# A change to a kernel

A Trainium2 kernel in Tile for eight cores. Each change is traced through the code before it is run; then its result is given, and at the end why.

## The inputs

From the reference program:

~~~python
D_MODEL = 1024
BATCH = 1
SEQ = 512
DEPTH = 1
CHUNK = 64
N_META = 16
LEAD = CHUNK - N_META
Q_BLOCK = 128
FOX_HEADS = 8
FOX_HEAD_DIM = 64
FOX_WIDTH = FOX_HEADS * FOX_HEAD_DIM
GDN_HEADS = 8
GDN_KEY_DIM = 128
GDN_VAL_DIM = 128
GDN_K_WIDTH = GDN_HEADS * GDN_KEY_DIM
GDN_V_WIDTH = GDN_HEADS * GDN_VAL_DIM
GDN_CONV_CH = 2 * GDN_K_WIDTH + GDN_V_WIDTH
CONV_WIDTH = 4
D_FF = ((8 * D_MODEL + 3 * 256 - 1) // (3 * 256)) * 256
IN_SPLIT_SIZES = (FOX_WIDTH, FOX_WIDTH, FOX_WIDTH, FOX_HEADS,
                  GDN_K_WIDTH, GDN_K_WIDTH, GDN_V_WIDTH,
                  GDN_HEADS, GDN_HEADS, GDN_V_WIDTH,
                  D_MODEL, D_MODEL)
IN_WIDTH = sum(IN_SPLIT_SIZES)
ALPHA = (2.0 * DEPTH) ** 0.25
BETA = (8.0 * DEPTH) ** -0.25
LN_EPS = 1e-5
NORM_EPS = 1e-6
kernel_name = 'hybrid_fox_gdn_deepnorm_block'
_drawn_inputs = setup_float32
def setup_float32(seed: int = 0) -> dict:
    key = jax.random.key(0)
    ks = jax.random.split(key, 20)
    def nrm(k, shape, scale):
        return jax.random.normal(k, shape, jnp.float32) * scale
    dt = jnp.exp(jax.random.uniform(ks[8], (DEPTH, GDN_HEADS), jnp.float32,
                                    minval=float(np.log(1e-3)), maxval=float(np.log(1e-1))))
    return {
        'x': nrm(ks[0], (BATCH, SEQ, D_MODEL), 1.0),
        'meta_tokens': nrm(ks[1], (N_META, D_MODEL), 1.0),
        'ln_in_g': 1.0 + nrm(ks[2], (D_MODEL,), 0.02),
        'ln_in_b': nrm(ks[3], (D_MODEL,), 0.02),
        'w_in': nrm(ks[4], (DEPTH, D_MODEL, IN_WIDTH), D_MODEL ** -0.5),
        'b_f': 3.0 + nrm(ks[5], (DEPTH, FOX_HEADS), 0.1),
        'conv_w': nrm(ks[6], (DEPTH, CONV_WIDTH, GDN_CONV_CH), CONV_WIDTH ** -0.5),
        'a_log': jnp.log(jax.random.uniform(ks[7], (DEPTH, GDN_HEADS), jnp.float32, minval=1.0, maxval=16.0)),
        'dt_bias': dt + jnp.log(-jnp.expm1(-dt)),
        'gdn_norm_w': 1.0 + nrm(ks[9], (DEPTH, GDN_VAL_DIM), 0.02),
        'w_out_a': nrm(ks[10], (DEPTH, FOX_WIDTH, D_MODEL), FOX_WIDTH ** -0.5),
        'w_out_b': nrm(ks[11], (DEPTH, GDN_V_WIDTH, D_MODEL), GDN_V_WIDTH ** -0.5),
        'w_o': nrm(ks[12], (DEPTH, D_MODEL, D_MODEL), D_MODEL ** -0.5 * BETA),
        'ln1_g': 1.0 + nrm(ks[13], (DEPTH, D_MODEL), 0.02),
        'ln1_b': nrm(ks[14], (DEPTH, D_MODEL), 0.02),
        'w_gate': nrm(ks[15], (DEPTH, D_MODEL, D_FF), D_MODEL ** -0.5),
        'w_up': nrm(ks[16], (DEPTH, D_MODEL, D_FF), D_MODEL ** -0.5),
        'w_down': nrm(ks[17], (DEPTH, D_FF, D_MODEL), D_FF ** -0.5 * BETA),
        'ln2_g': 1.0 + nrm(ks[18], (DEPTH, D_MODEL), 0.02),
        'ln2_b': nrm(ks[19], (DEPTH, D_MODEL), 0.02),
    }
def setup_float32(seed=0):
    import zlib
    import numpy as np
    out = dict(_drawn_inputs(seed))
    spreads = {}
    factors = {'b_f': 64.0,
     'gdn_norm_w': 24.609,
     'ln1_b': 2.744,
     'ln2_g': 24.606,
     'ln2_b': 24.093,
     'w_out_a': 5.759}
    for name, (base, spread) in spreads.items():
        noise = np.random.default_rng([zlib.crc32(name.encode()), seed]).standard_normal(out[name].shape)
        drawn = base * np.exp(spread * noise) if base else spread * noise
        out[name] = __import__('jax').numpy.asarray(drawn.astype(out[name].dtype))
    for name, factor in factors.items():
        out[name] = (out[name] * factor).astype(out[name].dtype)
    return out
def setup_inputs():
    return {k: jnp.asarray(v).astype(jnp.bfloat16) for k, v in setup_float32(0).items()}
~~~

## The kernel

This version passes the check below. Parts that the changes do not touch are left out, as marked.

~~~python
import numpy as np
import ml_dtypes
import concourse.bass as bass
from concourse import mybir
BF = mybir.dt.bfloat16
F32 = mybir.dt.float32
AF = mybir.ActivationFunctionType
OP = mybir.AluOpType
AX = mybir.AxisListType
ALPHA = 2.0 ** 0.25
LN_EPS = 1e-5
NORM_EPS = 1e-6
LN2 = float(np.log(2.0))
D = 1024
DFF = 2816
COL = dict(qa=0, ka=512, va=1024, fa=1536, gb=1544, ab=4616, bb=4624, zb=4632, ga=5656, gbt=6680)
GROUPS = [(0, 3, 112, 384), (3, 5, 384, 640)]
FB = [(0, 128), (128, 128), (256, 96)]
C8 = ("core_a", "core_b", "hbm")
def input_shard_spec():
    return {"w_gate": (None, None, C8), "w_up": (None, None, C8), "w_down": (None, C8, None)}
def _consts():
    p = np.arange(128)
    ident = np.eye(128)
    lstrict = (p[:, None] > p[None, :]).astype(np.float64)
    j = p[:, None]
    i = p[None, :]
    m_d = ((i > j) & (i // 16 == j // 16)).astype(np.float64)
    m_o = ((i > j) & (i // 16 != j // 16)).astype(np.float64)
    neg = np.where(i > j, -1e30, 0.0)
    ones = np.ones((128, 128))
    uext = (p[:, None] <= np.arange(640)[None, :]).astype(np.float64)
    return np.concatenate([ident, lstrict, m_d, m_o, neg, ones, uext], axis=1)
def kernel(tc, ins, outs):
    nc = tc.nc
# ... lines 36 to 47 left out
    with es:
        cp = es.enter_context(tc.tile_pool(name="cp", bufs=1))
        sp = es.enter_context(tc.tile_pool(name="sp", bufs=1))
        pp = es.enter_context(tc.tile_pool(name="pp", bufs=2, space=bass.MemoryType.PSUM))
        pb = es.enter_context(tc.tile_pool(name="pb", bufs=1, space=bass.MemoryType.PSUM))
        def S(name, shape, dt=BF, bufs=None, tag=None):
            return sp.tile(shape, dt, name=name, tag=tag or name, **({} if bufs is None else dict(bufs=bufs)))
        def PS(shape, dt=F32, q="M"):
            return pp.tile(shape, dt, name="ps" + q, tag=q, bufs=1 if q in "MG" else 2)
        xt = [S(f"x{c}", [128, 1024]) for c in range(5)]
        cst = cp.tile([128, cst_np.shape[1]], BF, name="cst")
        hnT = S("hnT", [128, 8, 640])
        nhalf = cp.tile([128, 8], F32, name="nhalf")
        idpad = cp.tile([128, 512], BF, name="idpad")
        v.memset(idpad[:, 128:512], 0.0)
        v.memset(xt[0][96:112, :], 0.0)
        v.memset(nhalf[:], -0.5)
        epsc = cp.tile([128, 3], F32, name="epsc")
# ... lines 66 to 68 left out
        def loadx(eng, c):
            eng.dma_start(out=xt[c][:], in_=ins["x"][0, 128 * (c - 1):128 * c, :])
# ... lines 71 to 82 left out
        rows = cp.tile([28, 128], BF, name="rows")
        gp.memset(qT[64:128, :], 0.0)
        gp.memset(kT[64:128, :], 0.0)
        for n, nm in enumerate(("ln_in_g", "ln_in_b")):
            gp.dma_start(out=rows[8 * n:8 * n + 8, :], in_=ins[nm][:].rearrange("(k p) -> k p", p=128))
        for t in cv + P2:
            gp.memset(t[:, 0:112], 0.0)
        ident = cst[:, 0:128]
        gp.tensor_copy(out=idpad[:, 0:128], in_=ident)
        lstrict = cst[:, 128:256]
        m_d = cst[:, 256:384]
# ... lines 94 to 97 left out
        def warm(n, after=None, w=384):
            pw = pb.tile([128, 1024], F32, name="pw", tag="big")
            with tc.issue_after(after) if after is not None else contextlib.nullcontext():
                for _ in range(n):
                    r = pe.matmul(pw[:, 0:w], idpad[:, 128:256], idpad[:, 128:128 + w], start=True, stop=True)
            return r.ins
        pid_sy = sy.partition_id()
        for jj in range(3):
            sy.dma_start(out=rows[16 + 4 * jj:20 + 4 * jj, :],
                         in_=ins["conv_w"][0, :, 1024 * jj:1024 * jj + 1024][:, bass.ds(pid_sy * 128, 128)])
        wfab = cp.tile([128, 8, 3], BF, name="wfab")
        par = cp.tile([128, 3], BF, name="par")
        wqkv = cp.tile([128, 8, 384], BF, name="wqkv", tag="wqkv")
        def wslice(col, width, pid):
            return w_in[:, COL[col]:COL[col] + 8 * width][:, bass.ds(pid * width, width)].rearrange("(k p) c -> p k c", p=128)
        def load_qkv(jj):
            sy.dma_start(out=wqkv[:, :, 128 * jj:128 * jj + 128],
                         in_=w_in[:, 1544 + 1024 * jj:2568 + 1024 * jj][:, bass.ds(pid_sy * 128, 128)].rearrange("(k p) c -> p k c", p=128))
        load_qkv(1)
        for n, nm in enumerate(("fa", "ab", "bb")):
            sy.dma_start(out=wfab[:, :, n:n + 1],
                         in_=w_in[:, COL[nm]:COL[nm] + 8][:, bass.ds(pid_sy, 1)].rearrange("(k p) c -> p k c", p=128))
        for n, nm in enumerate(("b_f", "dt_bias", "a_log")):
            sy.dma_start(out=par[:, n:n + 1], in_=ins[nm][:, bass.ds(pid_sy, 1)].partition_broadcast(128).rearrange("p a b -> p (a b)"))
        load_qkv(2)
        load_qkv(0)
        sy.dma_start(out=cst[:, 128:768], in_=cst_d[:, 128:768])
        sy.dma_start(out=cst[:, 768:1408], in_=cst_d[:, 768:1408])
        wvz = cp.tile([128, 8, 192], BF, name="wvz", tag="wvz")
        sy.dma_start(out=wvz[:, :, 64:192], in_=wslice("zb", 128, pid_sy))
        sy.dma_start(out=wvz[:, :, 0:64], in_=wslice("va", 64, pid_sy))
        wqk = cp.tile([128, 8, 128], BF, name="wqk", tag="wqk")
        sy.dma_start(out=wqk[:, :, 0:64], in_=wslice("qa", 64, pid_sy))
        sy.dma_start(out=wqk[:, :, 64:128], in_=wslice("ka", 64, pid_sy))
        gnw = cp.tile([128, 128], BF, name="gnw")
        sy.dma_start(out=gnw[:], in_=ins["gdn_norm_w"][0:1, :].partition_broadcast(128).rearrange("p a b -> p (a b)"))
        def wchunk(nm, view, shape, tag=None, bufs=1):
            t = cp.tile([128] + list(shape), BF, name="w_" + nm, tag=tag or "w_" + nm, bufs=bufs)
            sy.dma_start(out=t[:], in_=view)
            return t
        def rowsw(ap, r0, n):
            return ap[r0:r0 + n * 128, :].rearrange("(k p) c -> p k c", p=128)
        def gate_chunk(n):
            return wchunk(f"g{n}", w_in[:, COL["ga"] + 512 * n:COL["ga"] + 512 * n + 512].rearrange("(k p) c -> p k c", p=128), (8, 512), tag=f"wgate{n}")
        wgate = [gate_chunk(n) for n in range(4)]
        woa = wchunk("oa", rowsw(ins["w_out_a"][0], 0, 4), (4, 1024))
        wob = cp.tile([128, 8, 1024], BF, name="wob", tag="wob")
        for n in range(2):
            sy.dma_start(out=wob[:, 4 * n:4 * n + 4, :], in_=rowsw(ins["w_out_b"][0], 512 * n, 4))
        wgu = cp.tile([128, 8, 704], BF, name="wgu")
        sy.dma_start(out=wgu[:, :, 0:352], in_=ins["w_gate"][0].rearrange("(k p) c -> p k c", p=128))
        sy.dma_start(out=wgu[:, :, 352:704], in_=ins["w_up"][0].rearrange("(k p) c -> p k c", p=128))
        wd = cp.tile([128, 3, 1024], BF, name="wd")
        sy.dma_start(out=wd[:, 0:2, :], in_=ins["w_down"][0][0:256, :].rearrange("(k p) c -> p k c", p=128))
        sy.dma_start(out=wd[0:96, 2, :], in_=ins["w_down"][0][256:352, :])
        gb1 = cp.tile([128, 2, 8], BF, name="gb1")
        for n, nm in enumerate(("ln1_g", "ln1_b")):
            sy.dma_start(out=gb1[:, n, :], in_=ins[nm][:].rearrange("a (k p) -> p (a k)", p=128))
        avg = cp.tile([128, 256], F32, name="avg")
        sy.dma_start(out=avg[:], in_=avg_d[:, :])
        ln2g = cp.tile([128, 256], BF, name="ln2g")
        ln2b = cp.tile([128, 256], BF, name="ln2b")
        for t, nm in ((ln2g, "ln2_g"), (ln2b, "ln2_b")):
            for h in range(4):
                sy.dma_start(out=t[32 * h:32 * h + 32, :],
                             in_=ins[nm][0:1, 256 * h:256 * h + 256].partition_broadcast(32).rearrange("p a b -> p (a b)"))
        mvs = [S(f"mv{c}", [128, 5], F32) for c in range(5)]
        def stats(c):
            r0 = 96 if c == 0 else 0
            m = mvs[c][r0:128, :]
            x = xt[c][r0:128, :]
            if c in (0, 4):
                junk = S("junk", [128, 1024], tag="sg0")
                s.activation(out=junk[r0:128, :], in_=x, func=AF.Copy, scale=-1.0 / 1024.0, accum_out=m[:, 4:5])
                s.activation(out=junk[r0:128, :], in_=x, func=AF.Square, bias=m[:, 4:5], accum_out=m[:, 1:2])
                return
            st = S(f"st{c}", [128, 2, 6], F32)
            for hh in range(2):
                v.bn_stats(out=st[r0:128, hh, :], in_=x[:, 512 * hh:512 * hh + 512])
            v.bn_aggr(out=m[:, 0:2], in_=st[r0:128].rearrange("p a b -> p (a b)"))
            v.tensor_scalar(out=m[:, 2:3], in0=m[:, 1:2], scalar1=LN_EPS, scalar2=None, op0=OP.add)
            return gp.tensor_tensor(out=m[:, 3:4], in0=m[:, 2:3], in1=nhalf[:, 0:1], op=OP.pow)
        def norm(c):
            r0 = 96 if c == 0 else 0
            m = mvs[c][r0:128, :]
            x = xt[c][r0:128, :]
            if c in (0, 4):
                v.tensor_scalar(out=x, in0=x, scalar1=m[:, 4:5], scalar2=m[:, 3:4], op0=OP.add, op1=OP.mult)
            else:
                v.tensor_scalar(out=x, in0=x, scalar1=m[:, 0:1], scalar2=m[:, 3:4], op0=OP.subtract, op1=OP.mult)
        def to_feature_major(gi, k):
            t0, t1, c0, c1 = GROUPS[gi]
            pst = PS([128, 384], BF, q="BMBG"[k % 4])
            for c in range(t0, t1):
                r0 = 96 if c == 0 else 0
                pe.transpose(pst[:, 128 * (c - t0) + r0:128 * (c - t0) + 128], xt[c][r0:128, 128 * k:128 * k + 128], ident[r0:128, r0:128])
            src = pst[:, c0 - 128 * t0:c1 - 128 * t0]
            if k in ((0, 2, 3, 5, 6), (1, 4, 7))[gi]:
                s.activation(out=hnT[:, k, c0:c1], in_=src, func=AF.Identity, scale=rc[:, k:k + 1], bias=rc[:, 8 + k:9 + k])
            else:
                v.tensor_scalar(out=hnT[:, k, c0:c1], in0=src, scalar1=rc[:, k:k + 1], scalar2=rc[:, 8 + k:9 + k], op0=OP.mult, op1=OP.add)
        ET = mybir.EngineType
        rc = cp.tile([128, 28], F32, name="rc")
        diag = [[cp.tile([128, 128], BF, name=f"dg{jj}{i}") for i in range(4)] for jj in range(3)]
        def dg(jj, i):
            return gp.tensor_scalar(out=diag[jj][i][:], in0=ident, scalar1=rc[:, 16 + 4 * jj + i:17 + 4 * jj + i], scalar2=None, op0=OP.mult)
        def stats_tail(c):
            r0 = 96 if c == 0 else 0
            m = mvs[c][r0:128, :]
            v.tensor_scalar(out=m[:, 2:3], in0=m[:, 1:2], scalar1=1.0 / 1024.0, scalar2=LN_EPS, op0=OP.mult, op1=OP.add)
            gp.tensor_tensor(out=m[:, 3:4], in0=m[:, 2:3], in1=nhalf[r0:128, 0:1], op=OP.pow)
        parf = cp.tile([128, 3], F32, name="parf")
        nea = cp.tile([128, 1], F32, name="nea")
# ... lines 211 to 222 left out
        def fab(gi):
            t0, t1 = GROUPS[gi][0:2]
            psf[gi] = PS([128, 3, 3], q="AM"[gi])
            for c in range(t0, t1):
                for k in range(8):
                    pe.matmul(psf[gi][:, c - t0, :], hnT[:, k, 128 * c:128 * c + 128], wfab[:, k, :], start=(k == 0), stop=(k == 7))
        def softplus(gi):
            t0, t1 = GROUPS[gi][0:2]
            g = slice(t0, t1)
            p = psf[gi][:, 0:t1 - t0, :]
            sa_, sc_, y_, e_, d_ = [t[:, :, g] for t in (sa, sc, y0, ey, dn)]
# ... lines 234 to 275 left out
        def part(n, i, w):
            return bigs[n][:, 5 * w * i:5 * w * (i + 1)].rearrange("p (c w) -> p c w", w=w)
        Nd, No, Ld, Lo, X0, N2 = [part(0, i, 128) for i in range(6)]
        L2, N4, L4, L8, X1, X2 = [part(1, i, 128) for i in range(6)]
        X3, Qn, QT, Q2, Q2T, Q4 = [part(2, i, 128) for i in range(6)]
        V0, V1, V2 = [part(3, i, 256) for i in range(3)]
        V3, UW = [S(nm, [128, 5, 256]) for nm in ("V3", "UW")]
        kdec = S("kdec", [128, 5, 128])
        MT = S("MT", [128, 5, 128])
# ... lines 285 to 297 left out
        def bc3(m, nt):
            return m.unsqueeze(1).broadcast_to([128, nt, 128])
        def evac(o, i, eng, scale=None):
            if eng == "a":
                s.activation(out=o, in_=i, func=AF.Copy, scale=1.0 if scale is None else scale)
            elif scale is None:
                v.tensor_copy(out=o, in_=i)
            else:
                v.tensor_scalar(out=o, in0=i, scalar1=scale, scalar2=None, op0=OP.mult)
        def zv_mm(c):
            w = 64 if c == 0 else 192
            ps = PS([128, 192], q="G")
            with tc.issue_after(hold["pe"]) if c > 1 else contextlib.nullcontext():
                for k in range(8):
                    pe.matmul(ps[:, 0:w], hnT[:, k, 128 * c:128 * c + 128], wvz[:, k, 0:w], start=(k == 0), stop=(k == 7))
            s.copy(out=vz[:, c, 0:w], in_=ps[:, 0:w])
        def zv_gate(c):
            if c > 0:
                thz = S("thz", [128, 128], F32)
                s.activation(out=thz[:], in_=vz[:, c, 64:192], func=AF.Tanh, scale=0.5)
                zz = S("zz", [128, 128], F32)
                with tc.issue_after(hold["no"].ins):
                    gp.tensor_tensor(out=zz[:], in0=vz[:, c, 64:192], in1=gw[:], op=OP.mult)
                    gp.tensor_tensor(out=thz[:], in0=thz[:], in1=zz[:], op=OP.mult)
                    gp.tensor_tensor(out=zw[:, c, :], in0=thz[:], in1=zz[:], op=OP.add)
        def decays(gi):
            t0, t1 = GROUPS[gi][0:2]
            T = range(t0, t1)
            nt = t1 - t0
            gl = slice(t0, t1)
            q = "AB"[gi]
            gm = hold["gm"][gi] = [[S(f"gm{a}{c}", [128, 128]) for a in range(2)] for c in T]
# ... lines 330 to 339 left out
        def delta(gi):
# ... lines 341 to 343 left out
            T = range(t0, t1)
            gl = slice(t0, t1)
            sl = slice(128 * t0, c1)
            c1st = max(t0, 1)
            TT = range(c1st, t1)
            q = "AB"[gi]
            ew = v if gi == 0 else gp
            def norm2(n_, jj):
                sq = hold["sq"]
                if gi == 0 or jj == 1:
                    s.activation(out=sq[n_][:, sl], in_=cv[jj][:, sl], func=AF.Square)
                else:
                    gp.tensor_tensor(out=sq[n_][:, sl], in0=cv[jj][:, sl], in1=cv[jj][:, sl], op=OP.mult)
                pss = PS([128, 8], q=q)
                for c in T:
                    pe.matmul(pss[:, c - t0:c - t0 + 1], sq[n_][:, 128 * c:128 * c + 128], ones[:, 0:1], start=True, stop=True)
                return pss
            def mm_all(dst, lt, r, eng, tiles=T, scale=None):
                ps = PS([128, len(tiles), 128], q=q)
                for m_, c in enumerate(tiles):
                    pe.matmul(ps[:, m_, :], lt[:, c, :], r[:, c, :], start=True, stop=True)
                evac(dst[:, tiles[0]:tiles[-1] + 1, :], ps[:], eng, scale)
            def mm_add(dst, lt, src):
                ps = PS([128, nt, 128], q=q)
                for c in T:
                    pe.matmul(ps[:, c - t0, :], lt[:, c, :], src[:, c, :], start=True, stop=True)
                v.tensor_tensor(out=dst[:, gl, :], in0=ps[:], in1=src[:, gl, :], op=OP.add)
            def mm_vec(dst, src, lt, tiles, eng="a"):
                tiles = list(tiles)
                for a in range(0, len(tiles), 2):
                    two = tiles[a:a + 2]
                    w = slice(two[0], two[-1] + 1)
                    ps = PS([128, len(two), 256], q=q)
                    for m_, c in enumerate(two):
                        if dst is UW:
                            pe.matmul(ps[:, m_, :], ident, src[:, c, :], start=True, stop=False)
                        pe.matmul(ps[:, m_, :], lt[:, c, :], src[:, c, :], start=(dst is not UW), stop=True)
                    if dst is UW:
                        for m_, c in enumerate(two):
                            evac(UW[:, c, :], ps[:, m_, :], eng, brk[:, c:c + 1])
                    elif dst is V1:
                        evac(dst[:, w, :], ps[:], eng)
                    else:
                        v.tensor_tensor(out=dst[:, w, :], in0=ps[:], in1=src[:, w, :], op=OP.add)
            ps = PS([128, 512], q=q)
# ... lines 389 to 419 left out
            for c in T:
                kc = cv[1][:, 128 * c:128 * c + 128]
                pe.matmul(psk[:, c - t0, :], kc, kc, start=True, stop=True)
            yield
            for c in T:
# ... lines 425 to 429 left out
            for c in T:
                pe.transpose(psl[:, c - t0, 0:128], Nd[:, c, :], ident)
            evac(Ld[:, gl, :], psl[:, :, 0:128], "a")
            v.tensor_tensor(out=X0[:, gl, :], in0=bc3(ident, nt), in1=Nd[:, gl, :], op=OP.subtract)
            yield
            mm_all(N2, Ld, Nd, "a")
# ... lines 436 to 442 left out
            for c in TT:
                pe.transpose(psl[:, c - t0, :], No[:, c, :], ident)
            evac(Lo[:, c1st:t1, :], psl[:, c1st - t0:nt, :], "d")
            mm_add(X2, L4, X1)
# ... lines 447 to 455 left out
            for c in T:
                pe.transpose(pst[:, c - t0, 0:128], cv[2][:, 128 * c:128 * c + 128], ident)
                pe.transpose(pst[:, c - t0, 128:256], cv[1][:, 128 * c:128 * c + 128], ident)
            mm_add(X3, L8, X2)
            for c in T:
# ... lines 461 to 482 left out
            if gi == 0:
                pss2 = PS([128, 128], q="A")
                pe.matmul(pss2[:], kdec[:, 0, :], UW[:, 0, 0:128], start=True, stop=True)
                v.tensor_copy(out=St[:, 1, :], in_=pss2[:])
            mm_all(Q4, Q2T, Q2, "a", TT)
            yield
            psq = PS([128, nt, 128], q=q)
            for c in TT:
                pe.matmul(psq[:, c - t0, :], cv[1][:, 128 * c:128 * c + 128], cv[0][:, 128 * c:128 * c + 128], start=True, stop=True)
            for c in TT:
                v.scalar_tensor_tensor(out=attnT[:, c, :], in0=psq[:, c - t0, :], scalar=rk[:, c:c + 1], in1=dm[2][:, c, :], op0=OP.mult, op1=OP.mult)
# ... lines 494 to 499 left out
            for c in TT:
                if c < 4:
                    pe.matmul(psm[:, c - t0, :], UW[:, c, 128:256], kdec[:, c, :], start=True, stop=True)
                    v.scalar_tensor_tensor(out=MT[:, c, :], in0=ident, scalar=Ef[:, c:c + 1], in1=psm[:, c - t0, :], op0=OP.mult, op1=OP.add)
                pe.matmul(psw[:, c - t0, :], ident, qdT[:, c, :], start=True, stop=False)
                pe.matmul(psw[:, c - t0, :], UW[:, c, 128:256], attnT[:, c, :], start=False, stop=True)
            s.copy(out=Qe[:, c1st:t1, :], in_=psw[:, c1st - t0:nt, :])
            yield
            yield
            pss = norm2(1, 0)
            v.tensor_scalar(out=ssq[:, gl], in0=pss[:, 0:nt], scalar1=128.0 * NORM_EPS, scalar2=512.0 * NORM_EPS * NORM_EPS, op0=OP.mult, op1=OP.add)
        with tc.manual_schedule(engines={ET.DVE, ET.Activation, ET.Pool, ET.PE}):
            warm(20)
            psr = PS([128, 28], BF)
            pe.transpose(psr[:, 0:28], rows[:], ident[0:28, 0:28])
            warm(5)
            stats(0)
# ... lines 517 to 531 left out
            def adv(g, n=1):
                for _ in range(n):
                    next(g)
# ... lines 535 to 591 left out
            adv(dB, 3)
            for gl in (slice(0, 3), slice(3, 5)):
                v.scalar_tensor_tensor(out=irk[:, gl], in0=ssk[:, gl], scalar=0.5, in1=rk[:, gl], op0=OP.mult, op1=OP.mult)
                v.tensor_tensor(out=kdc[:, gl], in0=rk[:, gl], in1=decT[:, gl, 127], op=OP.mult)
# ... lines 596 to 602 left out
        gw = cp.tile([128, 128], F32, name="gw")
# ... lines 604 to 620 left out
        def qk(gi):
            t0, t1, c0, c1 = GROUPS[gi]
            n = c1 - c0
            ps = PS([128, 512])
            with tc.issue_after(hold["pe"]):
                for k in range(8):
                    pe.matmul(ps[:, 0:n], wqk[:, k, :], hnT[:, k, c0:c1], start=(k == 0), stop=(k == 7))
            s.activation(out=qT[0:64, c0:c1], in_=ps[0:64, 0:n], func=AF.Copy, scale=0.125)
            v.tensor_copy(out=kT[0:64, c0:c1], in_=ps[64:128, 0:n])
        def forget_rows():
# ... lines 631 to 645 left out
            for n, r0 in enumerate((64, 96)):
                gp.tensor_tensor(out=kT[r0:r0 + 5, :].rearrange("p (c t) -> p c t", t=128), in0=cu[:, n, :].unsqueeze(1).broadcast_to([5, 5, 128]),
                                in1=ident[0:5, 0:5].unsqueeze(2).broadcast_to([5, 5, 128]), op=OP.mult)
        def attend(c):
            ps = pb.tile([128, 1024], F32, name="big", tag="big")
# ... lines 651 to 653 left out
            e1 = min(end, 384)
            pe.matmul(ps[:, base:base + e1 - 112], q, kT[:, 112:e1], start=True, stop=(c > 2), skip_group_check=True)
            if end > 384:
                pe.matmul(ps[:, 512:512 + end - 384], q, kT[:, 384:end], start=True, stop=False, skip_group_check=True)
            dcol = base + 128 * c - 112
            pe.matmul(ps[:, dcol:dcol + 128], ident, negm, start=False, stop=True, skip_group_check=True)
            nkeys = end - 112
            nmx = S(f"nmx{c}", [128, 1], F32)
            v.reduce_max(out=nmx[:], in_=ps[:, base:base + nkeys], axis=AX.X, negate=True)
            P = P2[c % 2]
            sm = S(f"sm{c}", [128, 2], F32)
# ... lines 665 to 667 left out
            for kc in range(c + 1):
                pe.transpose(pt[:, kc, :], P[:, 128 * kc:128 * kc + 128], ident)
            PT = S("PT", [128, 5, 128], BF, bufs=2)
            evac(PT[:, 0:c + 1, :], pt[:, 0:c + 1, :], "a")
# ... lines 672 to 701 left out
        def load_wo():
            parts = []
            for pool_, nm, k0, n_ in ((cp, "wqk", 0, 1), (cp, "wqkv", 1, 3), (cp, "wvz", 4, 1), (sp, "hnT", 5, 3)):
                t = pool_.tile([128, n_, 1024], BF, name="wo" + nm, tag=nm)
                sy.dma_start(out=t[:], in_=rowsw(ins["w_o"][0], 128 * k0, n_))
                parts += [t[:, i, :] for i in range(n_)]
            return parts
        sd = side()
        next(sd)
# ... lines 711 to 717 left out
        for c in range(1, 5):
            if c < 4:
                pss2 = PS([128, 128], q="A")
                pe.matmul(pss2[:], MT[:, c, :], St[:, c, :], start=True, stop=False)
                pe.matmul(pss2[:], kdec[:, c, :], UW[:, c, 0:128], start=False, stop=True)
                v.tensor_copy(out=St[:, c + 1, :], in_=pss2[:])
            pso = PS([128, 128], q="ABBAB"[c])
            pe.matmul(pso[:], Qe[:, c, :], St[:, c, :], start=True, stop=False)
            pe.matmul(pso[:], attnT[:, c, :], UW[:, c, 0:128], start=False, stop=True)
            osq = S("osq", [128, 128], BF, bufs=2)
            hold["rec"] = s.activation(out=osq[:], in_=pso[:], func=AF.Square, accum_out=oms[:, c:c + 1])
# ... lines 729 to 737 left out
        def gate(n):
            ps = PS([128, 4, 64], q="G")
            for m in range(4):
                for k in range(8):
                    pe.matmul(ps[:, m, :], wgate[n][:, k, 128 * m:128 * m + 128], hoT[:, k, :], start=(k == 0), stop=(k == 7))
            dst = sg[n // 2][:, 4 * (n % 2):4 * (n % 2) + 4, :]
            s.activation(out=dst, in_=ps[:], func=AF.Tanh, scale=0.5)
            gp.tensor_scalar(out=dst, in0=dst, scalar1=1.0, scalar2=0.5 / ALPHA, op0=OP.add, op1=OP.mult)
# ... lines 746 to 748 left out
        gbc = S("gbc", [128, 8, 64])
        gp.tensor_copy(out=gbc[:], in_=gb1[:, 0, :].unsqueeze(2).broadcast_to([128, 8, 64]))
        nones = S("nones", [128, 128])
        gp.memset(nones[:], -1.0 / 1024.0)
# ... lines 753 to 776 left out
        for n in range(4):
            pe.transpose(pst[:, n, :], R1a[:, 2 * n:2 * n + 2, :].rearrange("p a b -> p (a b)"), ident[0:64, 0:64])
        v.tensor_copy(out=yT[:, 0:4, :], in_=pst[:])
        pst = PS([128, 8, 64], BF, q="B")
        for n in range(8):
            pe.transpose(pst[:, n, :], R1b[:, n, :], ident[0:64, 0:64])
        yl = v.tensor_copy(out=yT[:, 4:12, :], in_=pst[:])
        mixT = S("mixT", [128, 8, 64], tag="x1")
# ... lines 785 to 790 left out
        for hh in range(4):
            psB = PS([128, 2, 64], q="BM"[hh % 2])
            for m in range(2):
                for k in range(8):
                    pe.matmul(psB[:, m, :], wob[:, k, 128 * (2 * hh + m):128 * (2 * hh + m) + 128], yT[:, 4 + k, :], start=(k == 0), stop=(k == 7))
            sl = slice(2 * hh, 2 * hh + 2)
            tB = S("tB", [128, 2, 64], F32, bufs=2)
            v.tensor_tensor(out=tB[:], in0=sg[1][:, sl, :], in1=psB[:], op=OP.mult)
            sX = v.tensor_tensor(out=mixT[:, sl, :], in0=tB[:], in1=tA[:, sl, :], op=OP.add)
        def ln_parts(ps, tagn, a, xm, mid):
            st = S("lst" + tagn, [128, 9], F32)
            v.bn_stats(out=st[:, 0:6], in_=ps[:])
            v.bn_aggr(out=st[:, 6:8], in_=st[:, 0:6])
            v.scalar_tensor_tensor(out=st[:, 7:8], in0=st[:, 6:7], scalar=st[:, 6:7], in1=st[:, 7:8], op0=OP.mult, op1=OP.add)
            v.tensor_scalar(out=st[:, 8:9], in0=st[:, 6:7], scalar1=-1.0, scalar2=None, op0=OP.mult)
            pq = PS([128, 3], q="GM"[int(tagn[-1])])
            pe.matmul(pq[:], avg[:, a:a + 128], st[:, 6:9], start=True, stop=True)
            mm = S("lmm" + tagn, [128, 5], F32)
            v.tensor_tensor(out=mm[:, 0:3], in0=pq[:], in1=epsc[:], op=OP.add)
            v.scalar_tensor_tensor(out=mm[:, 3:4], in0=mm[:, 0:1], scalar=mm[:, 2:3], in1=mm[:, 1:2], op0=OP.mult, op1=OP.add)
            gp.tensor_tensor(out=mm[:, 4:5], in0=mm[:, 3:4], in1=nhalf[:, 0:1], op=OP.pow)
            mid(xm, mm[:, 2:3])
            return mm[:, 4:5]
        pH = [PS([128, 4, 64], q="A") for n in range(2)]
        for n in range(2):
            pe.matmul(pH[n][:].rearrange("p k t -> p (k t)"), ident, hoT[:, 4 * n:4 * n + 4, :].rearrange("p k t -> p (k t)"), start=True, stop=False, skip_group_check=True)
        with tc.issue_after(sX.ins):
            v.tensor_reduce(out=wsum[:, 7:8], in_=whalf[:, 3, :], axis=AX.X, op=OP.add)
        gp.tensor_scalar(out=wbar[:], in0=wsum[:], scalar1=-1.0 / 1024.0, scalar2=None, op0=OP.mult)
        psM = PS([128, 64], q="G")
        mb = S("mb", [128, 64], F32)
        def mean(after):
            with tc.issue_after(after):
                for k in range(8):
                    pe.matmul(psM[:], nones[:], hoT[:, k, :], start=(k == 0), stop=False, skip_group_check=True)
                for k in range(8):
                    pe.matmul(psM[:], wbar[:, k:k + 1].broadcast_to([128, 128]), mixT[:, k, :], start=False, stop=(k == 7), skip_group_check=True)
                v.tensor_copy(out=mb[:], in_=psM[:])
        for i, (k, m) in enumerate([(k, m) for k in range(6) for m in range(8)] + [(k, m) for h in range(2) for k in (6, 7) for m in range(4 * h, 4 * h + 4)]):
            if i == 48:
                mean(last_o.ins)
            if True:
                last_o = pe.matmul(pH[m // 4][:, m % 4, :], wo[k][:, 128 * m:128 * m + 128], mixT[:, k, :], start=False, stop=(k == 7), skip_group_check=True)
        psC = PS([128, 6, 64], q="M")
        for m, (o, w) in enumerate(FB):
            for g in range(2):
                for k in range(8):
                    last_c = pe.matmul(psC[0:w, 2 * m + g, :], wgu[:, k, 352 * g + o:352 * g + o + w], gb1[:, 1, k:k + 1].broadcast_to([128, 64]), start=(k == 0), stop=(k == 7))
        hc = S("hc", [128, 8, 64], tag="x4")
        hsq = S("hsq", [128, 8, 64], tag="V3")
        hg = [S(f"hg{n}", [128, 4, 64]) for n in range(2)]
        hP = [S(f"hP{n}", [128, 4, 64]) for n in range(2)]
        for n in range(2):
            sl = slice(4 * n, 4 * n + 4)
            with tc.issue_after(lg.ins) if n else contextlib.nullcontext():
                v.tensor_tensor(out=hc[:, sl, :], in0=pH[n][:], in1=mb[:].unsqueeze(1).broadcast_to([128, 4, 64]), op=OP.add)
            lg = v.tensor_tensor(out=hg[n][:], in0=hc[:, sl, :], in1=gbc[:, sl, :], op=OP.mult)
            s.activation(out=hsq[:, sl, :], in_=hc[:, sl, :], func=AF.Square)
        cc0 = S("cc0", [128, 6], F32)
        cc1 = S("cc1", [128, 6], F32)
        cc2 = S("cc2", [128, 6], F32)
        psV = PS([64, 1], q="B")
        for m in range(8):
            last_m = pe.matmul(psV[:], hsq[:, m, :], ones[:, 0:1], start=(m == 0), stop=(m == 7))
        warm(5, last_m.ins)
        rv = S("rv", [64, 2], F32)
        v.tensor_scalar(out=rv[:, 0:1], in0=psV[:], scalar1=1.0 / 1024.0, scalar2=LN_EPS / ALPHA ** 2, op0=OP.mult, op1=OP.add)
        gp.tensor_tensor(out=rv[:, 1:2], in0=rv[:, 0:1], in1=nhalf[0:64, 0:1], op=OP.pow)
        dgR = S("dgR", [64, 64], F32)
        v.tensor_scalar(out=dgR[:], in0=ident[0:64, 0:64], scalar1=rv[:, 1:2], scalar2=None, op0=OP.mult)
        def h1blk(k):
            return hP[k // 4][:, k % 4, :]
        hall = S("hall", [128, 2, 8, 256], tag="big0")
        part_ = S("partial", [128, 4, 1024], tag="big1")
        R2 = S("R2", [128, 2, 8, 256], tag="big2")
        ev = cp.tile([128, 8, 1024], BF, name="ev", tag="wob")
        actT = S("actT", [128, 3, 2, 256], tag="hnT")
        rown = S("rown", [128, 64], F32)
        Rall = S("Rall", [128, 8, 64], F32, tag="UW")
        ffw = S("ffw", [128, 2, 4, 256], F32, tag="big3")
        with tc.collective(replica_groups=G8, shared_outs=[hall[:], R2[:], ev[:], Rall[:]], sems=9) as cc:
            for n in range(2):
                inc = cc.remote_dma_broadcast_einops(hall[:, n], hg[n][:].rearrange("p k t -> p (k t)"), remote_sem=cc.sems[n], repeat="R p f -> S p R f")
                cc.wait_inc(cc.sems[n], inc, acquire=[hall[:, n]])
            def spread(after):
                with tc.issue_after(after):
                    psR = pb.tile([128, 1024], F32, name="psR", tag="big")
                    pe.matmul(psR[:, 0:64], onesf[:], dgR[:], start=True, stop=True)
                    rl = v.tensor_copy(out=rown[:], in_=psR[:, 0:64])
                inc = cc.remote_dma_broadcast_einops(Rall[:], rown[:], remote_sem=cc.sems[8], repeat="R p f -> S p R f")
                cc.wait_inc(cc.sems[8], inc, acquire=[Rall[:]])
                with tc.issue_after(rl.ins):
                    for w, a, e in ((128, 0, 4), (96, 4, 6)):
                        v.tensor_copy(out=cc0[0:w, a:e], in_=psC[0:w, a:e, 0])
                        gp.tensor_scalar(out=cc1[0:w, a:e], in0=cc0[0:w, a:e], scalar1=0.5, scalar2=None, op0=OP.mult)
                        gp.tensor_scalar(out=cc2[0:w, a:e], in0=cc0[0:w, a:e], scalar1=0.5 / ALPHA, scalar2=None, op0=OP.mult)
            for hf in range(2):
                psu = [[PS([128, 256], q=("AA", "BB", "MG")[m][g]) for g in range(2)] for m in range(3)]
                for n in range(2):
                    for m, (o, w) in enumerate(FB):
                        for g in range(2):
                            for kk, k in enumerate(range(4 * n, 4 * n + 4)):
                                mv_ = hall[:, n].rearrange("p r (k t i) -> p t r k i", k=4, t=4)[:, 2 * hf:2 * hf + 2, :, kk, :]
                                lu = pe.matmul(psu[m][g][0:w, :], wgu[:, k, 352 * g + o:352 * g + o + w], mv_, start=(n == 0 and kk == 0), stop=(n == 1 and kk == 3))
                            if hf == 0 and n == 0 and m == 0 and g == 0:
                                spread(lu.ins)
                def tri(ap):
                    return ap.rearrange("p (t r i) -> p t r i", t=2, r=8)
                for m, (o, w) in enumerate(FB):
                    Rv = Rall[0:w].rearrange("p r (t i) -> p t r i", t=4)[:, 2 * hf:2 * hf + 2]
                    g1, gc, u1, pr = [ffw[0:w, m % 2, x, :] for x in range(4)]
                    tf = S("tf", [128, 256], F32, bufs=2)
                    v.tensor_tensor(out=tri(g1), in0=tri(psu[m][0][0:w, :]), in1=Rv, op=OP.mult)
                    s.activation(out=tf[0:w, :], in_=g1, func=AF.Tanh, scale=0.5, bias=cc1[0:w, 2 * m:2 * m + 1])
                    s.activation(out=gc, in_=g1, func=AF.Identity, scale=0.5 / ALPHA, bias=cc2[0:w, 2 * m:2 * m + 1])
                    v.tensor_tensor(out=tri(u1), in0=tri(psu[m][1][0:w, :]), in1=Rv, op=OP.mult)
                    v.scalar_tensor_tensor(out=pr, in0=tf[0:w, :], scalar=1.0, in1=gc, op0=OP.add, op1=OP.mult)
                    v.scalar_tensor_tensor(out=actT[0:w, m, hf, :], in0=u1, scalar=cc0[0:w, 2 * m + 1:2 * m + 2], in1=pr, op0=OP.add, op1=OP.mult)
                if hf == 0:
                    for n in range(2):
                        sl = slice(4 * n, 4 * n + 4)
                        v.tensor_tensor(out=hc[:, sl, :], in0=hg[n][:], in1=rown[:].unsqueeze(1).broadcast_to([128, 4, 64]), op=OP.mult)
                        v.tensor_tensor(out=hP[n][:], in0=hc[:, sl, :], in1=gb1[:, 1, sl].unsqueeze(2).broadcast_to([128, 4, 64]), op=OP.add)
            def down(hf, nh):
                for t2 in range(2):
                    psd = PS([128, 512], q="AB"[t2])
                    for m, (o, w) in enumerate(FB):
                        pe.matmul(psd[:], actT[0:w, m, hf, 128 * t2:128 * t2 + 128], wd[0:w, m, 512 * nh:512 * nh + 512], start=(m == 0), stop=(m == 2))
                    o_ = part_[:, 2 * hf + t2, 512 * nh:512 * nh + 512]
                    if t2 == 0:
                        s.copy(out=o_, in_=psd[:])
                    else:
                        v.tensor_copy(out=o_, in_=psd[:])
                return sum(cc.remote_dma_broadcast_einops(
                    R2[32 * fq:32 * fq + 32, hf], part_[:, 2 * hf:2 * hf + 2, 256 * fq:256 * fq + 256],
                    remote_sem=cc.sems[2 + hf], rearrange="R (S p) t f -> S (t p) R f") for fq in (2 * nh, 2 * nh + 1))
            def finish(hf):
                psy = PS([128, 256], q="AB"[hf])
                for j in range(2):
                    for fq in range(4):
                        o_ = psy[32 * fq:32 * fq + 32, 128 * j:256] if j == 0 else psy[32 * fq:32 * fq + 32, 128:256]
                        pe.matmul(o_, h1blk(2 * fq + j)[:, 32 * hf:32 * hf + 32], idpad[:, 0:256] if j == 0 else ident, start=(j == 0), stop=False,
                                  tile_position=(0, 32 * fq), skip_group_check=True)
                for r in range(8):
                    pe.matmul(psy[:], ident, R2[:, hf, r, :], start=False, stop=(r == 7), skip_group_check=True)
                xf = S(f"xf{hf}", [128, 256], F32, tag=f"sg{hf}")
                def centre_g(o, nm, psy=psy):
                    v.scalar_tensor_tensor(out=o[:], in0=psy[:], scalar=nm, in1=ln2g[:], op0=OP.add, op1=OP.mult)
                rstd = ln_parts(psy, f"2{hf}", 128, xf, centre_g)
                fin = S(f"fin{hf}", [128, 256])
                v.scalar_tensor_tensor(out=fin[:], in0=xf[:], scalar=rstd, in1=ln2b[:], op0=OP.mult, op1=OP.add)
                return fin
            def gather(hf, fin):
                tot = [sum(cc.remote_dma_broadcast_einops(
                    ev[32 * hf:32 * hf + 32, :, 256 * fq:256 * fq + 256], fin[32 * fq:32 * fq + 32, :],
                    remote_sem=cc.sems[4 + 2 * hf + h], repeat="R p f -> S p R f") for fq in (2 * h, 2 * h + 1)) for h in range(2)]
                for h in range(2):
                    cc.wait_inc(cc.sems[4 + 2 * hf + h], tot[h], acquire=[ev[32 * hf:32 * hf + 32, :, 512 * h:512 * h + 512]])
            def store(hf):
                for h in range(2):
                    fs = slice(512 * h, 512 * h + 512)
                    for t2 in range(2):
                        eng = (sy, s)[t2] if hf else sy
                        q0 = 32 * hf + 16 * t2
                        r0 = 256 * hf + 128 * t2
                        eng.dma_start(out=out[0, r0:r0 + 128, fs].rearrange("(r i) f -> i r f", r=8), in_=ev[q0:q0 + 16, :, fs])
            tot = down(0, 0) + down(0, 1)
            cc.wait_inc(cc.sems[2], tot, acquire=[R2[:, 0]])
            tot = down(1, 0) + down(1, 1)
            cc.wait_inc(cc.sems[3], tot, acquire=[R2[:, 1]])
            fin0 = finish(0)
            fin1 = finish(1)
            gather(0, fin0)
            store(0)
            gather(1, fin1)
            store(1)
~~~

## The check

Each version is built for the chip and then run in the instruction-level simulator with its race detector on. The run must end, and the outputs must be finite and agree with the reference within bounds. A version can fail by a data race, a semaphore race, a deadlock, NaN or inf, wrong values, a read of memory that it has not written, or a refusal by the build. The simulator fills memory that was never written with NaN and refuses most reads of bytes that still belong to an earlier tile. Tile gives a tile its slot at its first write; tiles of one tag take their slots in the order in which the code first writes them, while other ready work may be reordered; a deadlock over slots is found when the kernel is built.

## Change 1, to the kernel above

~~~diff
--- before.py
+++ after.py
@@ -157,7 +157,8 @@
         sy.dma_start(out=avg[:], in_=avg_d[:, :])
         ln2g = cp.tile([128, 256], BF, name="ln2g")
         ln2b = cp.tile([128, 256], BF, name="ln2b")
-        for t, nm in ((ln2g, "ln2_g"), (ln2b, "ln2_b")):
+        ln1b = cp.tile([128, 256], BF, name="ln1b")
+        for t, nm in ((ln2g, "ln2_g"), (ln2b, "ln2_b"), (ln1b, "ln1_b")):
             for h in range(4):
                 sy.dma_start(out=t[32 * h:32 * h + 32, :],
                              in_=ins[nm][0:1, 256 * h:256 * h + 256].partition_broadcast(32).rearrange("p a b -> p (a b)"))
@@ -839,7 +840,8 @@
         hc = S("hc", [128, 8, 64], tag="x4")
         hsq = S("hsq", [128, 8, 64], tag="V3")
         hg = [S(f"hg{n}", [128, 4, 64]) for n in range(2)]
-        hP = [S(f"hP{n}", [128, 4, 64]) for n in range(2)]
+        hgT = S("hgT", [128, 2, 256])
+        hPT = S("hPT", [128, 2, 256])
         for n in range(2):
             sl = slice(4 * n, 4 * n + 4)
             with tc.issue_after(lg.ins) if n else contextlib.nullcontext():
@@ -858,8 +860,16 @@
         gp.tensor_tensor(out=rv[:, 1:2], in0=rv[:, 0:1], in1=nhalf[0:64, 0:1], op=OP.pow)
         dgR = S("dgR", [64, 64], F32)
         v.tensor_scalar(out=dgR[:], in0=ident[0:64, 0:64], scalar1=rv[:, 1:2], scalar2=None, op0=OP.mult)
-        def h1blk(k):
-            return hP[k // 4][:, k % 4, :]
+        psT = PS([128, 2, 256], q="B")
+        for b in range(2):
+            for hf in range(2):
+                for fq in (2 * b, 2 * b + 1):
+                    for j in range(2):
+                        k = 2 * fq + j
+                        last_t = pe.matmul(psT[32 * fq:32 * fq + 32, hf, 128 * j:128 * j + 128], hg[k // 4][:, k % 4, 32 * hf:32 * hf + 32], ident,
+                                           start=True, stop=True, tile_position=(0, 32 * fq), skip_group_check=True)
+        s.copy(out=hgT[:], in_=psT[:])
+        rpp = S("rpp", [128, 2], F32)
         hall = S("hall", [128, 2, 8, 256], tag="big0")
         part_ = S("partial", [128, 4, 1024], tag="big1")
         R2 = S("R2", [128, 2, 8, 256], tag="big2")
@@ -872,11 +882,15 @@
             for n in range(2):
                 inc = cc.remote_dma_broadcast_einops(hall[:, n], hg[n][:].rearrange("p k t -> p (k t)"), remote_sem=cc.sems[n], repeat="R p f -> S p R f")
                 cc.wait_inc(cc.sems[n], inc, acquire=[hall[:, n]])
+            rppp = []
             def spread(after):
                 with tc.issue_after(after):
                     psR = pb.tile([128, 1024], F32, name="psR", tag="big")
                     pe.matmul(psR[:, 0:64], onesf[:], dgR[:], start=True, stop=True)
                     rl = v.tensor_copy(out=rown[:], in_=psR[:, 0:64])
+                    for hf in range(2):
+                        pe.matmul(psR[:, 64 + hf:65 + hf], avg[32 * hf:32 * hf + 32, 128:256], rv[32 * hf:32 * hf + 32, 1:2], start=True, stop=True)
+                rppp.append(psR[:, 64:66])
                 inc = cc.remote_dma_broadcast_einops(Rall[:], rown[:], remote_sem=cc.sems[8], repeat="R p f -> S p R f")
                 cc.wait_inc(cc.sems[8], inc, acquire=[Rall[:]])
                 with tc.issue_after(rl.ins):
@@ -907,10 +921,9 @@
                     v.scalar_tensor_tensor(out=pr, in0=tf[0:w, :], scalar=1.0, in1=gc, op0=OP.add, op1=OP.mult)
                     v.scalar_tensor_tensor(out=actT[0:w, m, hf, :], in0=u1, scalar=cc0[0:w, 2 * m + 1:2 * m + 2], in1=pr, op0=OP.add, op1=OP.mult)
                 if hf == 0:
+                    v.tensor_scalar(out=rpp[:], in0=rppp[0], scalar1=4.0, scalar2=None, op0=OP.mult)
                     for n in range(2):
-                        sl = slice(4 * n, 4 * n + 4)
-                        v.tensor_tensor(out=hc[:, sl, :], in0=hg[n][:], in1=rown[:].unsqueeze(1).broadcast_to([128, 4, 64]), op=OP.mult)
-                        v.tensor_tensor(out=hP[n][:], in0=hc[:, sl, :], in1=gb1[:, 1, sl].unsqueeze(2).broadcast_to([128, 4, 64]), op=OP.add)
+                        v.scalar_tensor_tensor(out=hPT[:, n, :], in0=hgT[:, n, :], scalar=rpp[:, n:n + 1], in1=ln1b[:], op0=OP.mult, op1=OP.add)
             def down(hf, nh):
                 for t2 in range(2):
                     psd = PS([128, 512], q="AB"[t2])
@@ -926,11 +939,7 @@
                     remote_sem=cc.sems[2 + hf], rearrange="R (S p) t f -> S (t p) R f") for fq in (2 * nh, 2 * nh + 1))
             def finish(hf):
                 psy = PS([128, 256], q="AB"[hf])
-                for j in range(2):
-                    for fq in range(4):
-                        o_ = psy[32 * fq:32 * fq + 32, 128 * j:256] if j == 0 else psy[32 * fq:32 * fq + 32, 128:256]
-                        pe.matmul(o_, h1blk(2 * fq + j)[:, 32 * hf:32 * hf + 32], idpad[:, 0:256] if j == 0 else ident, start=(j == 0), stop=False,
-                                  tile_position=(0, 32 * fq), skip_group_check=True)
+                pe.matmul(psy[:], ident, hPT[:, hf, :], start=True, stop=False, skip_group_check=True)
                 for r in range(8):
                     pe.matmul(psy[:], ident, R2[:, hf, r, :], start=False, stop=(r == 7), skip_group_check=True)
                 xf = S(f"xf{hf}", [128, 256], F32, tag=f"sg{hf}")
~~~

### Trace

1. The diff, in order.
 - Hunk 1: new SBUF tile `ln1b` [128, 256] BF, filled by four `sy` DMAs from `ln1_b`.
 - Hunk 2: `hP` (two tiles of 512 B) goes; `hgT` and `hPT`, [128, 2, 256] BF, come.
 - Hunk 3: `h1blk` goes; `psT` (tag B, one bank), 16 PE matmuls, an ACT copy to `hgT`, tile `rpp` [128, 2] F32.
 - Hunk 4: in `spread`, two matmuls into `psR[:, 64:66]`; that view is kept in `rppp`.
 - Hunk 5: at `hf == 0`, `rpp` and `hPT` are made on DVE in place of `hc` and `hP`.
 - Hunk 6: in `finish`, one matmul of `hPT[:, hf, :]` replaces eight tiled ones.
 - Semaphores: none added or removed by name.

2. `ln1b`. For h = 0 the DMA fills partitions 0..31 with features 0..255; for h = 3 it fills 96..127 with 768..1023. `ln1_b` has shape (1, 1024), so `[0:1, 256 * h:256 * h + 256]` is in bounds. All 128 partitions are written under this name before the DVE read, and Tile orders DMA against DVE. Closed.

3. Space. Per partition: minus 1024 B for `hP`; plus 1024 + 1024 + 512 and a few bytes for `rpp`. Growth is about 1.5 KiB. The total cannot be formed from the printed lines, so this stays a small open chance of H.

4. `psT` layout. [128, 2, 256] F32 is 2048 B per partition, exactly one bank. First trip: b=0, hf=0, fq=0, j=0, k=0: stationary `hg[0][:, 0, 0:32]` (K=128, M=32), moving `ident`, output partitions 0..31, columns 0..127. Middle: b=1, hf=0, fq=2, j=1, k=5: `hg[1][:, 1, 0:32]`, partitions 64..95, columns 128..255. Last: b=1, hf=1, fq=3, j=1, k=7: `hg[1][:, 3, 32:64]`, partitions 96..127, columns 384..511. Each of the 16 blocks of 32 by 128 is written once, and together they fill the tile. Row t of quadrant fq at column 128j+p is feature 256fq+128j+p, as `psy` needs.

5. Does a later `start=True` in that bank spoil an earlier block? The Trainium skill's PSUM page says that the start flag clears written bits, not data, over bank × quadrant. Nothing accumulates here, so every block keeps its value. Do two column tiles in one bank collide? The same page lets different column tiles use one bank on disjoint partitions, and `tile_position=(0, 32 * fq)` keeps row position 0 throughout with all 128 rows. Closed by that argument.

6. Slots of tag B (two). `psV` is read by the DVE line for `rv[:, 0:1]`; `psT` is read by `s.copy(out=hgT[:], in_=psT[:])`. Then `psu[1][0]` and `psu[1][1]` take the two slots after those reads. Neither read depends on `psu`, so no cycle. ACT reading PSUM and writing BF to SBUF is legal.

7. The `psR` life. Tag "big", one buffer; no later printed "big" tile follows it, so holding it until `rpp` blocks nothing. PE order: the `dgR` matmul, then two matmuls that wait for the DVE `rown` copy since it reads the same bank. The DVE copy waits only for the first matmul. No cycle. `rl` is still the copy, so `issue_after(rl.ins)` is as before.

8. The value in `psR[:, 64 + hf]`. It is the sum over 32 partitions of `avg[32hf+t, 128+p]` times `rv[32hf+t, 1]`. The contents of `avg_d` are left out, but `ln_parts(psy, ..., 128, ...)` takes a mean with this slice over four quadrants of one token, which calls for 0.25 where t = p mod 32. That gives 0.25·rstd, and `scalar1=4.0` restores it. Dtypes are both F32. Values agree.

9. Which array rows do these two matmuls use? No `tile_position` is given. For hf=0 both operands start at partition 0 with K=32; for hf=1 both start at 32 with K=32. The TensorE page says the row position follows the start partition of `lhsT`/`rhs`, so these are row tiles (0, 0) and (32, 0), on disjoint row groups, which run concurrently some 4 ns apart. Outputs are `psR[:, 64:65]` and `psR[:, 65:66]`: byte offsets 256 and 260, the same bank, all four quadrants.

10. Does anything hold the second until the first has written? There is no instruction between them and no reader of column 64 before column 65 is issued. Both are TensorE, so queue order is all there is. The PSUM page says different row tiles may not access one bank at once and software must synchronise them; it records wrong sums at one or two columns. The Tile rule for a same-bank pair gives two TensorE instructions queue order only, and excepts row tiles from its safety. Completion in program order does not close this, since the writes of 128 rows by two streams overlap in time.

11. Is it perhaps the same as printed older lines? `to_feature_major` puts a K=32 transpose at rows 96..127 beside K=128 ones in one bank, but the K=128 ones also use row group 96, so those share array rows. The old `finish` tiles differ only in columns. The new pair is the first printed one with disjoint row groups in one bank of one tile. The suspicion stands.

12. `rpp` and `hPT`. `spread` runs in the first trip of hf=0, before `rppp[0]` is read. The DVE op has one PSUM input; `hPT` is made from SBUF inputs that all start at partition 0, with a [128, 1] F32 scalar. `hPT[:, n, :]` uses `rpp[:, n:n + 1]` where n is the half: partition 32fq+t matches token 32n+t. Values equal the old `hg·rstd + b`.

13. `finish`. `pe.matmul(psy[:], ident, hPT[:, hf, :], start=True, ...)` covers the whole [128, 256] tile, and the eight `R2` matmuls add to set bits. Both halves of `hPT` are written before `finish(0)`. `hc` loses only its rewrite; no later printed line reads it.

14. Weighing. Layout, values, slots and writers close. The fault expected is the pair of `avg`/`rv` matmuls from row tiles 0 and 32 into the one bank of `psR`, ordered by nothing but the queue on any schedule: a PSUM bank conflict. The residual doubt is whether the detector follows row tiles; if it does not, the arithmetic would pass.

Verdict before the run: it fails with a data race (chance of passing: 37 in 100).

### Result

The version failed with a data race.

~~~text
concourse.bass_interp.WorkerRaceCondition: Worker process crashed during simulation: 1 (exit code 1), 2 (exit code 1), 3 (exit code 1), 4 (exit code 1), 5 (exit code 1), 6 (exit code 1), 7 (exit code 1), 8 (exit code 1)
Worker 1 raised bass_rust.PsumBankConflict: PSUM bank conflict (core 0): PE WRITE(psR_1770) and the earlier PE WRITE(psR_1770) both use PSUM bank 6, partitions 0-31, and nothing orders them: the earlier instruction is PE instruction #1726 and engine PE is only synchronized with PE instructions through #1721. PSUM collision: two Tensor Engine matmuls from different row tiles (stationary operands at SBUF partitions 0 and 32, tiling mode 32x128) write the same PSUM bank quadrant (partitions 0-127 and 0-127) without ordering. The PE array runs different row tiles of one tiling mode concurrently; o [cut]
Prior Instruction I-1773 :  PE Matmult wait:S[DVE_88]>=194 out=[dt.float32@psR_1770_set+64:[[1024, 128], [1, 1]]] in=[dt.float32@rv_1722_set+1:[[2, 32], [1, 1]], dt.float32@avg_197_set+128:[[256, 32], [1, 128]]] start_tensor_calc=True stop_tensor_calc=True tile_size=(32, 128) tile_position=(0, 0)  layer=timed_kernel
Current Instruction I-1774 :  PE Matmult out=[dt.float32@psR_1770_set+65:[[1024, 128], [1, 1]]] in=[dt.float32@rv_1722_set+65:[[2, 32], [1, 1]], dt.float32@avg_197_set+8320:[[256, 32], [1, 128]]] start_tensor_calc=True stop_tensor_calc=True tile_size=(32, 128) tile_position=(32, 0)  update:S[PE_88]+=4 layer=timed_kernel
Prior Instruction Traceback:
File "kernel.py", line 910, in kernel
spread(lu.ins)
File "kernel.py", line 892, in spread
pe.matmul(psR[:, 64 + hf:65 + hf], avg[32 * hf:32 * hf + 32, 128:256], rv[32 * hf:32 * hf + 32, 1:2], start=True, stop=True)
~~~

## Trying a fix

Step 10 found this fault. I-1773 and I-1774 are its hf=0 and hf=1 matmuls, at tile positions (0, 0) and (32, 0), in bank 6. PE is synchronized only through #1721, while the earlier write is #1726. The message's explanation is cut.

~~~diff
--- before.py
+++ after.py
@@ -883,5 +883,4 @@
                 inc = cc.remote_dma_broadcast_einops(hall[:, n], hg[n][:].rearrange("p k t -> p (k t)"), remote_sem=cc.sems[n], repeat="R p f -> S p R f")
                 cc.wait_inc(cc.sems[n], inc, acquire=[hall[:, n]])
-            rppp = []
             def spread(after):
                 with tc.issue_after(after):
@@ -890,6 +889,6 @@
                     rl = v.tensor_copy(out=rown[:], in_=psR[:, 0:64])
                     for hf in range(2):
-                        pe.matmul(psR[:, 64 + hf:65 + hf], avg[32 * hf:32 * hf + 32, 128:256], rv[32 * hf:32 * hf + 32, 1:2], start=True, stop=True)
-                rppp.append(psR[:, 64:66])
+                        pe.matmul(psR[:, 64:65], avg[32 * hf:32 * hf + 32, 128:256], rv[32 * hf:32 * hf + 32, 1:2], start=True, stop=True)
+                        v.tensor_scalar(out=rpp[:, hf:hf + 1], in0=psR[:, 64:65], scalar1=4.0, scalar2=None, op0=OP.mult)
                 inc = cc.remote_dma_broadcast_einops(Rall[:], rown[:], remote_sem=cc.sems[8], repeat="R p f -> S p R f")
                 cc.wait_inc(cc.sems[8], inc, acquire=[Rall[:]])
@@ -922,5 +921,4 @@
                     v.scalar_tensor_tensor(out=actT[0:w, m, hf, :], in0=u1, scalar=cc0[0:w, 2 * m + 1:2 * m + 2], in1=pr, op0=OP.add, op1=OP.mult)
                 if hf == 0:
-                    v.tensor_scalar(out=rpp[:], in0=rppp[0], scalar1=4.0, scalar2=None, op0=OP.mult)
                     for n in range(2):
                         v.scalar_tensor_tensor(out=hPT[:, n, :], in0=hgT[:, n, :], scalar=rpp[:, n:n + 1], in1=ln1b[:], op0=OP.mult, op1=OP.add)
~~~

Both matmuls now write column 64. The DVE read of the first result waits for its write, and the second matmul must wait for that read, so the two row tiles are ordered through DVE. No tile, byte of space or semaphore is added; one more DVE instruction is. The DVE line needs only the preceding matmul, so no cycle appears. The unprinted avg_d still carries a small risk that wrong values were hidden. Chance of passing: 86 in 100.

The patched version passed the check.

The run confirms that the order through DVE closes the conflict; the patched version was not run on a chip. Only the tail of the message's explanation is cut: the printed part names the two row tiles and the shared bank quadrant. The patch cures the fault: the second matmul overwrites column 64 only after DVE has read the first result. It gives up the overlap of the two row tiles. Another mend would be one K=64 matmul over a zero-padded two-column copy of `rv`, at the cost of a new tile.

## Why change 1 failed

The deciding rule stands on the Trainium skill's PSUM page: different row tiles may not write one bank and quadrant at the same time, and software must order them. Queue order does not, for row tiles of one tiling mode.

Before the change `spread` issued one matmul into `psR`, so there was no second row tile to order.

A chip could be harmed too: the PSUM page records such pairs, with silently wrong sums at 1 to 2 columns, and these outputs are one column each (this kernel on a chip: not run).

The trace in hindsight. The forecast was right. Steps 9 and 10 decided it and hold. Step 14's doubt whether the detector follows row tiles is settled: it does.

The patched version keeps the rest of the change, so its run settles step 3's open doubt over space (the tiles fit) and agrees with the closures of steps 5 and 6. The patch reads `psR` for `rpp` already in `spread`, so its run does not test the longer life of `psR` in step 7; that change 1 was built and reached the simulator shows that its slots did not deadlock. Step 8 rested on the contents of `avg_d`, which are left out; the outputs passed.

To carry over. When a change adds matmuls in different row tiles of the PE array (K = 32 with operands at different multiples of 32, or K = 64 at partitions 0 and 64), check that their outputs lie in different PSUM banks or different 32-partition quadrants, or that the later matmul waits until the earlier one has completed, for instance through another engine's read of its result. PE queue order does not separate different row tiles of one tiling mode.
